# A change to a kernel

A Trainium2 kernel in raw Bass. Each change is traced through the code before it is run; then its result is given, and at the end why.

## The inputs

From the reference program:

~~~python
D_MODEL = 1024
BATCH = 1
SEQ = 512
DEPTH = 2
GRID_W = 64
CTX_LEN = 256
HEAD_DIM = 64
MIX_WIDTH = D_MODEL
ATT_WIDTH = MIX_WIDTH // 2
RET_WIDTH = MIX_WIDTH // 4
FOURIER_WIDTH = MIX_WIDTH - ATT_WIDTH - RET_WIDTH
ATT_Q_HEADS = ATT_WIDTH // HEAD_DIM
ATT_KV_HEADS = ATT_Q_HEADS // 4
ATT_GROUP = ATT_Q_HEADS // ATT_KV_HEADS
KV_WIDTH = ATT_KV_HEADS * HEAD_DIM
WINDOW = 128
BLOCK = 128
RET_HEADS = RET_WIDTH // HEAD_DIM
RET_CHUNK = 128
FOURIER_GROUPS = 4
FOURIER_DIM = FOURIER_WIDTH // FOURIER_GROUPS
PROJ_SIZES = (ATT_WIDTH, KV_WIDTH, KV_WIDTH, RET_WIDTH, RET_WIDTH, RET_WIDTH, RET_WIDTH, RET_WIDTH, FOURIER_WIDTH)
PROJ_WIDTH = ATT_WIDTH + 2 * KV_WIDTH + 5 * RET_WIDTH + FOURIER_WIDTH
D_FF = 4 * D_MODEL
N_MOD = 6
ROPE_BASE = 10000.0
EPS = 1e-6
NEG_INF = -1e30
kernel_name = 'hybrid_parallel_heads_dit_block'
_drawn_inputs = setup_inputs
def setup_inputs(seed: int = 0) -> dict:
    key = jax.random.key(seed)
    ks = jax.random.split(key, 20)
    f32 = jnp.float32
    def nrm(k, shape, scale):
        return jax.random.normal(k, shape, f32) * scale
    base_logit = jnp.asarray(np.log(2.0 ** (5 + np.arange(RET_HEADS)) - 1.0), f32)
    return {
        'x': nrm(ks[0], (BATCH, SEQ, D_MODEL), 1.0),
        'c': nrm(ks[1], (BATCH, D_MODEL), 1.0),
        'ctx': nrm(ks[2], (BATCH, CTX_LEN, D_MODEL), 1.0),
        'c_ctx': nrm(ks[3], (D_MODEL,), 1.0),
        'w_mod': nrm(ks[4], (DEPTH, D_MODEL, N_MOD * D_MODEL), 0.5 * D_MODEL ** -0.5),
        'b_mod': nrm(ks[5], (DEPTH, N_MOD * D_MODEL), 0.01),
        'norm1_g': 1.0 + nrm(ks[6], (DEPTH, D_MODEL), 0.01),
        'norm2_g': 1.0 + nrm(ks[7], (DEPTH, D_MODEL), 0.01),
        'w_in': nrm(ks[8], (DEPTH, D_MODEL, PROJ_WIDTH), D_MODEL ** -0.5),
        'w_out': nrm(ks[9], (DEPTH, MIX_WIDTH, D_MODEL), MIX_WIDTH ** -0.5),
        'q_norm_g': 1.0 + nrm(ks[10], (DEPTH, HEAD_DIM), 0.01),
        'k_norm_g': 1.0 + nrm(ks[11], (DEPTH, HEAD_DIM), 0.01),
        'attn_sink': nrm(ks[12], (DEPTH, ATT_Q_HEADS), 0.5),
        'ret_decay_logit': base_logit[None, None, :] + nrm(ks[13], (DEPTH, 2, RET_HEADS), 0.1),
        'ret_gn_g': 1.0 + nrm(ks[14], (DEPTH, RET_WIDTH), 0.01),
        'fourier_w': nrm(ks[15], (DEPTH, FOURIER_GROUPS, FOURIER_DIM, FOURIER_DIM), FOURIER_DIM ** -0.5),
        'w_ff1': nrm(ks[16], (DEPTH, D_MODEL, D_FF), D_MODEL ** -0.5),
        'w_ff2': nrm(ks[17], (DEPTH, D_FF, D_MODEL), D_FF ** -0.5),
    }
def setup_inputs(seed=0):
    import zlib
    import numpy as np
    out = dict(_drawn_inputs(seed))
    spreads = {}
    factors = {'norm1_g': 8.0,
     'norm2_g': 8.0,
     'q_norm_g': 8.0,
     'k_norm_g': 8.0,
     'attn_sink': 8.0,
     'ret_gn_g': 8.0}
    for name, (base, spread) in spreads.items():
        noise = np.random.default_rng([zlib.crc32(name.encode()), seed]).standard_normal(out[name].shape)
        drawn = base * np.exp(spread * noise) if base else spread * noise
        out[name] = jnp.asarray(drawn.astype(out[name].dtype))
    for name, factor in factors.items():
        out[name] = (out[name] * factor).astype(out[name].dtype)
    return out
~~~

## The kernel

This version passes the check below. Parts that the changes do not touch are left out, as marked.

~~~python
import concourse.bass as bass
from concourse import mybir
from contextlib import ExitStack
P = 128
D, DEPTH, LAT, CTX = 1024, 2, 512, 256
KT = D // P
NT, NL = (LAT + CTX) // P, LAT // P
COLS = LAT + CTX
HD = 64
PROJ = 2304
GROUPS = [(0, 512), (512, 512), (1024, 512), (1536, 512), (2048, 256)]
DFF = 4096
# ... lines 13 to 15 left out
UP, UO, UF = 18, 8, 64
UL = UP + UO + UF
NMOD = 48
# ... lines 19 to 28 stand in the diff
    for g, (_, n) in enumerate(GROUPS):
        for t in range(NT):
            if layer == DEPTH - 1 and t >= NL and g in (0, 3, 4):
# ... lines 32 to 34 left out
def build(nc, a):
    fp32, f32r, bf16 = mybir.dt.float32, mybir.dt.float32r, mybir.dt.bfloat16
    ALU, ACT, AX = mybir.AluOpType, mybir.ActivationFunctionType, mybir.AxisListType.X
    stack = ExitStack()
    def sb(name, shape, dt=fp32):
        return stack.enter_context(nc.sbuf_tensor(name, shape, dt))
    def overlay(*plans):
        got = []
        for n, plan in enumerate(plans):
            inner = ExitStack()
            target = stack if n == len(plans) - 1 else inner
            got.append([target.enter_context(nc.sbuf_tensor(*p)) for p in plan])
            inner.close()
# ... lines 48 to 54 stand in the diff
         ("modst", [P, NST, UE], fp32)],
        [("Zs", [P, 2, 2, LAT], fp32), ("Zc", [P, 2, 2, CTX], fp32)],
        [("SD", [P, 2, NT, 2, P], fp32)],
# ... lines 58 to 62 left out
    PG = [Pq, Pk, Pr, Pg, Pu]
    (Rt, Tb, Ab, sqb, macc), (outs,), (_, _, scr), (qT, kT, rqT, rkT) = overlay(
        [("Rt", [P, COLS], fp32), ("Tb", [P, 2, COLS], fp32), ("Ab", [P, 2, COLS], fp32), ("sqb", [P, 2, COLS], fp32),
         ("macc", [P, 2, 512], fp32)],
        [("outs", [P, NL, D], fp32)],
        [("skip_q", [P, 4, COLS], fp32), ("skip_k", [P, COLS], fp32), ("scr", [P, 3, 512], fp32)],
        [("qT", [P, 4, COLS], fp32), ("kT", [P, COLS], fp32), ("rqT", [P, 2, COLS], fp32), ("rkT", [P, 2, COLS], fp32)])
    raw = sb("raw", [P, 2, UE])
    modraw = sb("modraw", [P, 2, UE])
    Whi = sb("Whi", [P, 2, UE], f32r)
    Wlo = sb("Wlo", [P, 2, UE], f32r)
    ident = sb("ident", [P, P])
# ... lines 75 to 81 stand in the diff
    WCS = sb("WCS", [P, 2, 2, P])
    bmodT = sb("bmodT", [P, DEPTH, NMOD])
    parT = sb("parT", [P, 48])
# ... lines 85 to 99 stand in the diff
    srt = sb("srt", [P, NT, 10])
    mx = sb("mx", [P, 2])
    nm = sb("nm", [P, 2, 8])
# ... lines 103 to 109 stand in the diff
    psA, psB, psS = pb("psA", 1024), pb("psB", 1024), pb("psS", 1024)
    pair = [psA, psB]
    ps6, ps7 = pb("ps6", 512), pb("ps7", 512)
    tokbank = [psA[:, 0:512], psA[:, 512:1024], psB[:, 0:512], psB[:, 512:1024], psS[:, 0:512], psS[:, 512:1024]]
# ... lines 114 to 120 stand in the diff
    S = {n: stack.enter_context(nc.semaphore(n)) for n in names}
    raw_in = [stack.enter_context(nc.semaphore(f"raw_in{i}")) for i in range(2)]
    mod_in = [stack.enter_context(nc.semaphore(f"mod_in{i}")) for i in range(2)]
    modst_in = [stack.enter_context(nc.semaphore(f"modst_in{i}")) for i in range(NST)]
    evac_index, n = {}, 0
# ... lines 126 to 129 left out
    TT = [NT, NL]
    CW = [COLS, LAT]
# ... lines 132 to 134 left out
    HPOS = [0, 2, 1, 3]
# ... lines 136 to 139 left out
    TR_FIRST = [0, len(trs[0])]
    WALK = [[4, 5, 0, 1, 2, 3], [5, 4, 3, 2, 1, 0]]
# ... lines 142 to 146 left out
    ITEM_FIRST = [0, 8 * TT[0]]
    def band(b):
        if b >= NL:
# ... lines 150 to 155 stand in the diff
            return "unit_done", UP * l + j + 1
        j -= UP
# ... lines 158 to 176 left out
    def _(sp):
# ... lines 178 to 190 left out
        def proj_src(l, u):
            g, part = u // 4, u % 4
            c0, n = GROUPS[g]
# ... lines 194 to 196 left out
        def ff1_src(l, f):
            return a["w_ff1"][l].rearrange("(k p) n -> p k n", p=P)[:, :, bass.ds(f * P, P)]
# ... lines 199 to 204 stand in the diff
                    .then_inc(S["tmp_in"], 16)
        con = S["consts_in"]
        sp.dma_start(ident[:, :], a["table"][:, T_ID:T_ID + P]).then_inc(con, 16)
        sp.dma_start(rows[0:96, 0, :], a["b_mod"].rearrange("l (t p) -> (l t) p", p=P)).then_inc(con, 16)
        for i, nme in enumerate(("norm1_g", "norm2_g")):
            sp.dma_start(rows[16 * i:16 * i + 16, 1, :], a[nme].rearrange("l (t p) -> (l t) p", p=P)).then_inc(con, 16)
        sp.dma_start(rows[32:40, 1, :], a["c"].rearrange("o (t p) -> (o t) p", p=P)).then_inc(con, 16)
        sp.dma_start(rows[40:48, 1, :], a["c_ctx"].rearrange("(t p) -> t p", p=P)).then_inc(con, 16)
        def first_mod(w):
            if w >= NST:
                sp.wait_ge(S["mod_used"], w - NST + 1)
            sp.dma_start(modst[:, w % NST, :].rearrange("p (k n) -> p k n", k=2), mod_src(0, w // 4, w % 4)).then_inc(modst_in[w % NST], 16)
# ... lines 217 to 227 stand in the diff
        for t in range(NT):
            src = a["x"][0, t * P:(t + 1) * P, :] if t < NL else a["ctx"][0, (t - NL) * P:(t - NL + 1) * P, :]
            sp.dma_start(Xin[:, t, :], src).then_inc(S["x_in"], 16)
        for w in range(NST, 16):
            first_mod(w)
        for l in range(DEPTH):
# ... lines 234 to 246 left out
            if l == 0:
                w = DFT_FIRST[l] + NL
                m_load(w, w % 2, modraw[:, w % 2, :], a["dft_ctx"])
# ... lines 250 to 258 stand in the diff
                    slot = (uf + k) % 2
                    if k < 4:
# ... lines 261 to 263 left out
                    if mod:
                        slot = (MOD1 + k) % 2
# ... lines 266 to 271 stand in the diff
            for k in range(4):
                u = uf + 60 + k
                w_load(u, u % 2, r4(u % 2), ff2_src(l, NCHUNK - 1, k), False)
        for t in range(NL):
            sp.wait_ge(S["out_a"] if t % 2 == 0 else S["out_d"], t // 2 + 1)
            sp.dma_start(a["out"][0, t * P:(t + 1) * P, :], outs[:, t, :]).then_inc(S["stored"], 16)
        sp.wait_ge(S["stored"], 16 * NL)
    @blk.gpsimd
    def _(pool):
        nc.gpsimd.memset(WCS[:, :, :, :], 0.0).then_inc(S["pool_init"], 1)
        nc.gpsimd.memset(ones[:, :], 1.0 / D).then_inc(S["pool_init"], 1)
        nc.gpsimd.memset(epst[:, :], EPS).then_inc(S["pool_init"], 1)
        def low_parts(u0, u1):
            with pool.Fori(u0 // 2, u1 // 2) as i:
                for s in range(2):
                    pool.wait_ge(S["hi_done"], i * 2 + s + 1)
# ... lines 288 to 293 stand in the diff
        def hi(slot, round_, sem, value):
            act.wait_ge(raw_in[slot], round_ * 16 + 16)
            if sem is not None:
                act.wait_ge(S[sem], value)
            nc.scalar.activation(Whi[:, slot, :], raw[:, slot, :], ACT.Copy).then_inc(S["hi_done"], 1)
        def hi_static(u):
            if u < DEPTH * UL:
                sem, value = unit_through(u - 2) if u >= 2 else (None, 0)
                hi(u % 2, u // 2, sem, value)
        act_count = [0]
        def link(ins):
            ins.then_inc(S["act"], 1)
            act_count[0] += 1
            act.wait_ge(S["act"], act_count[0])
        def stat_squares(n, m, cols, ready, value):
# ... lines 309 to 312 left out
            nc.scalar.activation(sqb[:, m % 2, 0:cols], X[:, m, 0:cols], ACT.Square).then_inc(S["stat_sq"], 1)
        def norm(n, cols):
            act.wait_ge(S["stat_used"], 8 * n + 8)
            nc.scalar.activation(Rt[:, 0:cols], psS[:, 0:cols], ACT.Sqrt, bias=epst[:, 0:1]).then_inc(S["rt_sqrt"], 1)
            for k in range(KT):
# ... lines 318 to 338 stand in the diff
        for m in range(KT):
            act.wait_ge(S["xT_ready"], m + 1)
            nc.scalar.activation(X[:, m, :], pair[m % 2][:, 0:COLS], ACT.Copy).then_inc(S["x_ready"], 1)
# ... lines 342 to 346 left out
        for l in range(DEPTH):
# ... lines 348 to 351 left out
            for u in range(UP):
                last_of_group = (u % 4 == 3) if u < 16 else (u == 17)
                if last_of_group:
# ... lines 355 to 357 left out
                    for j, (gg, t, w) in enumerate(tiles):
                        if gg != g:
                            continue
                        sem, value = proj_signal(l, g, t)
# ... lines 362 to 375 left out
            for j, (kind, i) in enumerate(trs[l]):
                act.wait_ge(S["tr_ready"], TR_FIRST[l] + j + 1)
                src = pair[(TR_FIRST[l] + j) % 2]
                if kind == "q":
                    dst, src = qT[:, :, i * P:(i + 1) * P], src[:, 0:512].rearrange("p (a b) -> p a b", a=4)
                elif kind == "k":
                    dst, src = kT[:, :], src[:, 0:COLS]
                else:
                    dst, src = (rqT if kind == "rq" else rkT)[:, i, 0:CW[l]], src[:, 0:CW[l]]
                nc.scalar.activation(dst, src, ACT.Copy).then_inc(S["tr_evac"], 1)
            act.wait_ge(S["mod_used"], DFT_FIRST[l] + NL)
            nc.scalar.activation(Zs[:, 0, :, :].rearrange("p a b -> p (a b)"), psA[:, :], ACT.Copy).then_inc(S["za_evac"], 1)
            if l == 0:
                act.wait_ge(S["mod_used"], DFT_FIRST[0] + NL + 1)
                nc.scalar.activation(Zc[:, :, :, :].rearrange("p a b c -> p (a b c)"), psS[:, :], ACT.Copy).then_inc(S["zc_evac"], 1)
            act.wait_ge(S["y_ready"], 2 * l + 1)
            nc.scalar.activation(Ahi[:, 6:8, 0:LAT], psA[:, :].rearrange("p (a b) -> p a b", a=2), ACT.Copy).then_inc(S["y_hi"], 1)
# ... lines 393 to 406 stand in the diff
            def query_hi(b):
                if b >= 2:
# ... lines 409 to 414 left out
            for s in range(n_items + 5):
                if s < n_items:
# ... lines 417 to 426 left out
                    nc.scalar.activation(Pb[:, it % 2, 0:w], pair[it % 2][:, 0:w], ACT.Exp, bias=nm[:, q, h:h + 1],
                                         scale=HD ** -0.5, accum_out=den[:, q, h:h + 1]).then_inc(S["s_exp"], 1)
# ... lines 429 to 476 left out
    def _(dve):
        V = nc.vector
        counts = {}
        def link(ins, sem="dve"):
            counts[sem] = counts.get(sem, 0) + 1
            ins.then_inc(S[sem], 1)
            dve.wait_ge(S[sem], counts[sem])
        def bc(ap, axis, shape):
            return ap.unsqueeze(axis).to_broadcast(shape)
# ... lines 486 to 503 left out
        def mod_reduce(l, chunk, g):
            dve.wait_ge(S["modp_ready"], g + 1)
            for s, ps in ((0, ps6), (1, ps7)):
                V.tensor_reduce(modT[:, l, bass.ds(chunk * 4, 4), s], ps[:, :].rearrange("p (t k) -> p t k", t=4),
                                axis=AX, op=ALU.add).then_inc(S["mod_red"], 1)
# ... lines 509 to 515 left out
        def norm(l, k, cols):
# ... lines 517 to 522 left out
            for j in range(KT):
# ... lines 524 to 527 left out
                V.tensor_scalar(Ab[:, j % 2, 0:LAT], Tb[:, j % 2, 0:LAT], gs[:, l, k, j, 0:1],
                                modT[:, l, 24 * k + j, 0:1], ALU.mult, ALU.add).then_inc(S["a_full"], 1)
                if j:
# ... lines 531 to 538 stand in the diff
                    o = ropeg[:, :, 2 * i + 1, :].rearrange("p t (r f i) -> p t r f i", r=2, f=2)
                    s = rope[:, :, 1, :].rearrange("p t (r f i) -> p t r f i", r=2, f=2)
# ... lines 541 to 543 left out
            link(V.tensor_scalar(lgt[:, 0, 8:16], x, -1.0, None, ALU.mult))
            link(V.tensor_tensor(lgt[:, 0, 0:8], x, lgt[:, 0, 8:16], ALU.max), "prep_lg")
# ... lines 546 to 558 stand in the diff
                link(V.tensor_copy(WCS[q, :, :, 64 * s:64 * s + 64],
                                   ps7[q, 0:256].rearrange("p (a b c) -> p a b c", a=2, b=2)), "prep_wd")
# ... lines 561 to 587 left out
        for l in range(DEPTH):
# ... lines 589 to 617 left out
            def qk(t):
                for v, nh, c0, i, sem in ((Pq[:, t, :], 8, 0, 0, "q_ready"), (Pk[:, t, 0:P], 2, 8, 1, "k_ready")):
                    if i == 0 and t >= TT[l]:
                        continue
                    v3 = v.rearrange("p (h d) -> p h d", h=nh)
                    link(V.tensor_tensor(v3, v3, bc(srt[:, t, c0:c0 + nh], 2, [P, nh, HD]), ALU.mult))
# ... lines 624 to 630 stand in the diff
                dve.wait_ge(S["p_ready"], evac_index[l, 2, t])
                rotate(Pr[:, t, 0:256], 4, rope[:, t, 2, :], rope[:, t, 3, :], 1, "rk_ready")
# ... lines 633 to 651 left out
            dve.wait_ge(S["mod_used"], DFT_FIRST[l] + NL)
            V.tensor_copy(Zs[:, 1, :, :].rearrange("p a b -> p (a b)"), psB[:, :]).then_inc(S["zb_evac"], 1)
            dve.wait_ge(S["y_hi"], 2 * l + 1)
            V.tensor_tensor(Alo[:, 6:8, 0:LAT], psA[:, :].rearrange("p (a b) -> p a b", a=2), Ahi[:, 6:8, 0:LAT], ALU.subtract).then_inc(S["y_lo"], 1)
# ... lines 656 to 706 stand in the diff
                for half_ in range(2):
                    V.tensor_tensor(kl[64 * half_:64 * half_ + 64, g, :], kT[q, :], kh[q, g, :], ALU.subtract).then_inc(S["kq_lo"], 1)
            def query_lo(b):
                for g in range(2):
                    dve.wait_ge(S["qb_hi"], 2 * (l * NT + b) + g + 1)
# ... lines 712 to 793 left out
    def _(pe):
        mm = nc.tensor.matmul
        def tr(out, in_, n=P):
            return nc.tensor.transpose(out, in_, ident[0:n, 0:n])
# ... lines 798 to 804 left out
        def stats(n, m, splits):
            pe.wait_ge(S["stat_sq"], 8 * n + m + 1)
            for c0, w in splits:
# ... lines 808 to 819 stand in the diff
        maccs = [macc[:, :, :], Tb[:, :, 0:MCH]]
        mod_sums(3, 3, maccs[0])
        pe.wait_ge(S["x_in"], 16 * NT)
# ... lines 823 to 836 left out
        for l in range(DEPTH):
# ... lines 838 to 881 left out
            for j, (kind, i) in enumerate(trs[l]):
# ... lines 883 to 893 left out
                else:
                    pe.wait_ge(S["rq_ready"], tb[2] + NL)
                    pe.wait_ge(S["rk_ready"], tb[3] + NL)
                    for t in range(TT[l]):
                        src = Pk[:, t, 256 + i * P:256 + (i + 1) * P] if kind == "rq" else Pr[:, t, i * P:(i + 1) * P]
# ... lines 899 to 909 left out
            if l == 0:
                w = DFT_FIRST[0] + NL
                pe.wait_ge(mod_in[w % 2], 16 * ((w - 16) // 2 + 1))
                tab = modraw[:, w % 2, :].rearrange("p (s k n) -> p s k n", s=2, k=2)
                for s in range(2):
                    for c in range(2):
                        for k in range(2):
# ... lines 917 to 922 stand in the diff
            for c in range(2):
                for s in range(2):
                    last = mm(psA[:, c * 512:(c + 1) * 512], WCS[:, s, c, :], Zs[:, s, c, :], start=(s == 0), stop=(s == 1))
            last.then_inc(S["y_ready"], 1)
            if l == 0:
                pe.wait_ge(S["zc_evac"], 1)
                for c in range(2):
# ... lines 930 to 970 stand in the diff
            n_items = 8 * TT[l]
# ... lines 972 to 1041 left out
                tile(pair[u % 2], uu % 2, k8, Ahi, Alo, CW[l]).then_inc(S["lin_ready"], 1)
# ... lines 1043 to 1053 left out
                tile(pair[k % 2], uu % 2, k8, Ahi, Alo, CW[l], a_wait(2 * l + 1) if k == 0 else None).then_inc(S["lin_ready"], 1)
# ... lines 1055 to 1078 left out
                        tile(pair[k % 2], slot, k8, Ahi, Alo, CW[l]).then_inc(S["lin_ready"], 1)
# ... lines 1080 to 1098 left out
                    tile(pair[m % 2], uu % 2, offs, Hhi[:, 1], Hlo[:, 1], CW[l]).then_inc(S["lin_ready"], 1)
# ... lines 1100 to 1112 left out
def tables():
# ... lines 1114 to 1116 left out
    tab = np.zeros((P, TABLE), f)
    tab[:, T_ID:T_ID + P] = np.eye(P)
# ... lines 1119 to 1125 stand in the diff
        ang = (pos.astype(f)[:, None] * fr[None, :]).astype(f).astype(np.float64)
        return np.cos(ang), np.sin(ang)
# ... lines 1128 to 1133 left out
    t0 = tab[:, T_TMP:]
# ... lines 1135 to 1139 left out
    j = np.arange(HD)
    ang = 2 * np.pi * (np.outer(j, j) % HD) / HD
# ... lines 1142 to 1148 stand in the diff
    lat = dft(LAT).reshape(2, NL, P, LAT).transpose(1, 2, 0, 3).reshape(NL, P, 2 * LAT)
    ctx = dft(CTX).reshape(2, 2, P, CTX).transpose(2, 0, 1, 3).reshape(P, 4 * CTX)
# ... lines 1151 to 1169 left out
~~~

## The check

Each version is built for the chip and then run in the instruction-level simulator with its race detector on. The run must end, and the outputs must be finite and agree with the reference within bounds. A version can fail by a data race, a semaphore race, a deadlock, NaN or inf, wrong values, a read of memory that it has not written, or a refusal by the build. The simulator fills memory that was never written with NaN and refuses most reads of bytes that still belong to an earlier tile. The race detector takes semaphore waits and drains, with what follows from them, as order. Queue order serves between TensorE's matmuls and transposes, except in the row-tile case below; on another engine it does not order a compute instruction's write after an earlier compute instruction's read, whatever the distance. It also counts as data races, when nothing orders them, two engines on one PSUM bank and 32-partition quadrant, reads included; two matmuls from different row tiles of one tiling mode into one bank and quadrant; and two Pool instructions in which different Q7 cores both read or both write the same 16 partitions, the cores being counted from each operand's start partition. A wait on an engine's compute instruction covers its earlier compute instructions. Most reads of SBUF or PSUM bytes last written under another tensor's name are refused, padding included.

## Change 1, to the kernel above

~~~diff
--- before.py
+++ after.py
@@ -19,10 +19,10 @@
 MCH = 512
 NST = 5
 EPS = 1e-6
-T_ID, T_MPREV, T_MNEXT, T_BLOCK, T_ROPE = 0, 128, 256, 384, 512
+T_ID, T_MPREV, T_MNEXT, T_ROPE = 0, 128, 256, 384
 T_TMP = T_ROPE + NL * 256
-TMP_DPOS, TMP_DNEG, TMP_MPOS, TMP_MNEG, TMP_C, TMP_S, TMP_IDX = 0, 128, 256, 384, 512, 640, 768
-TMP_W = 772
+TMP_DPOS, TMP_DNEG, TMP_MPOS, TMP_MNEG, TMP_C, TMP_S, TMP_IDX, TMP_XI = 0, 128, 256, 384, 512, 640, 768, 772
+TMP_W = TMP_XI + 2 * P
 TABLE = T_TMP + TMP_W
 def proj_tiles(layer):
     out = []
@@ -48,7 +48,7 @@
         return got
     X = sb("X", [P, KT, COLS])
     (rs,), (Ahi, Alo) = overlay(
-        [("ret_scratch", [P, 6, 512], fp32)],
+        [("ret_scratch", [P, 18, 512], fp32)],
         [("Ahi", [P, KT, COLS], f32r), ("Alo", [P, KT, COLS], f32r)])
     (Xin, rows, maskf, modst), (Zs, Zc), (SD,), (Pb, PTs, AO, _, qs, kh, kl), (Hhi, Hlo, tmpt), (Pq, Pk, Pr, Pg, Pu) = overlay(
         [("Xin", [P, NT, D], fp32), ("rows", [P, 2, P], fp32), ("maskf", [P, 2, P], fp32),
@@ -75,7 +75,6 @@
     ones = sb("ones", [P, P])
     identb = sb("identb", [P, P], bf16)
     maskb = sb("maskb", [P, 2, P], bf16)
-    block = sb("blockmask", [P, P])
     rope = sb("rope", [P, NL, 4, HD])
     ropeg = sb("ropeg", [P, NL, 4, HD])
     decay = sb("decay", [P, 2, 4, P])
@@ -85,15 +84,15 @@
     csil = sb("csil", [P, KT, 2])
     modT = sb("modT", [P, DEPTH, NMOD, 2])
     gs = sb("gs", [P, DEPTH, 2, KT, 2])
-    qkg = sb("qkg", [P, DEPTH, 2, HD])
-    gng = sb("gng", [P, DEPTH, 256])
+    qkg = sb("qkg", [P, 2, HD])
+    gng = sb("gng", [P, 256])
     sinkb = sb("sinkb", [P, DEPTH, 8])
     nsink = sb("nsink", [P, DEPTH, 8])
     dlog = sb("dlog", [P, DEPTH, 8])
     lgt = sb("lgt", [P, 4, 16])
-    XI = sb("XI", [P, 2, 4])
+    XQ = sb("XQ", [P, 2, 2, P])
+    lgp = sb("lgp", [P, 2, 2])
     ZE = sb("ZE", [P, 2, 4])
-    CDa = sb("CDa", [P, 8])
     CD = sb("CD", [P, 2, 2])
     fw = tmpt[:, TMP_W:TMP_W + 2 * HD].rearrange("p (q d) -> p q d", q=2)
     ssq = sb("ssq", [P, NT, 10])
@@ -103,7 +102,7 @@
     den = sb("den", [P, 2, 8])
     esi = sb("esi", [P, 8])
     es = sb("es", [P, 8])
-    gst = sb("gst", [P, 4, 8])
+    gst = sb("gst", [P, 3, 4, 8])
     epst = sb("epst", [P, 1])
     def pb(name, n):
         return stack.enter_context(nc.psum_tensor(name, [P, n], fp32))
@@ -114,7 +113,7 @@
     names = """consts_in x_in tmp_in stored rows_T par_ready csil_ready mod_used mod_step modp_ready mod_red mod_evac xT_ready x_ready
         stat_sq stat_used rt_sqrt dve a_full a_hi a_ready hi_done lo_done unit_done proj_ready p_ready qk_var qk_sqrt
         q_ready k_ready rq_ready rk_ready tr_ready tr_evac za_evac zb_evac zc_evac y_ready y_hi y_lo
-        kz_ready kv_ready st_ready sc_ready md_ready ret_ready g_cent g_sq g_var g_sqrt ro_ready rT_ready rT_hi rT_lo
+        kz_ready kv_ready st_ready sc_ready md_ready sd_zero xq_ready gg_ready ret_ready g_cent g_sq g_gate g_var g_sqrt ro_ready rT_ready rT_hi rT_lo
         kq_hi kq_lo qb_hi qb_lo s_ready s_max s_exp pt_ready pt_evac pv_ready es_in es_out ao_ready aoT_ready aoT_hi aoT_lo
         lin_ready relu_done h_full h_hi h_lo resid_done prep_lg prep_e prep_act prep_w prep_wd out_T out_a out_d
         act pool_init mask_ready""".split()
@@ -150,6 +149,24 @@
             return [], None, None
         ks = list(range(max(0, b - 1), min(NL, b + 2)))
         return ks, (0 if b > 0 else None), (len(ks) - 1 if b < NL - 1 else None)
+    def kz_at(e):
+        return rs[:, e // 2, (e % 2) * 256:(e % 2) * 256 + 256]
+    def cent_at(t):
+        return rs[:, t % 3, :]
+    def sq_at(t):
+        return rs[:, 3 + t % 2, :]
+    def sum_at(t):
+        return rs[:, 5, (t % 2) * 256:(t % 2) * 256 + 256]
+    def xq_at(t):
+        return rs[:, 12 + t % 2, :]
+    def md_at(t, d):
+        return rs[:, 14 + 2 * (t % 2) + d, :]
+    def kv_at(e):
+        s = e % 8
+        t, c = ((ps6, s * 256) if s < 2 else (ps7, (s - 2) * 256) if s < 4 else (psS, (s - 4) * 256))
+        return t[:, c:c + 256]
+    NST_E = 2 * (NT - 1)
+    Q_TR = [TR_FIRST[l] + TT[l] + 3 for l in range(DEPTH)]
     def unit_through(u):
         l, j = u // UL, u % UL
         if j < UP:
@@ -199,6 +216,9 @@
         def ff2_src(l, c, o):
             return a["w_ff2"][l].rearrange("(k p) n -> p k n", p=P)[:, bass.ds(c * CHUNK, CHUNK), o * 256:(o + 1) * 256]
         def tmp_load(l):
+            for i, nme in enumerate(("q_norm_g", "k_norm_g")):
+                sp.dma_start(qkg[:, i, :], a[nme][l].partition_broadcast(P)).then_inc(S["tmp_in"], 16)
+            sp.dma_start(gng[:, :], a["ret_gn_g"][l].partition_broadcast(P)).then_inc(S["tmp_in"], 16)
             sp.dma_start(tmpt[:, 0:TMP_W], a["table"][:, T_TMP:TABLE]).then_inc(S["tmp_in"], 16)
             for pp in range(2):
                 sp.dma_start(fw[:, pp, :], a["fourier_w"][l, 2 * pp:2 * pp + 2].rearrange("g c d -> (g c) d"))\
@@ -217,11 +237,7 @@
         for w in range(NST):
             first_mod(w)
         sp.dma_start(maskf[:, :, :], a["table"][:, T_MPREV:T_MPREV + 2 * P].rearrange("p (a b) -> p a b", a=2)).then_inc(con, 16)
-        sp.dma_start(block[:, :], a["table"][:, T_BLOCK:T_BLOCK + P]).then_inc(con, 16)
         sp.dma_start(rope[:, :, :, :].rearrange("p a b c -> p (a b c)"), a["table"][:, T_ROPE:T_TMP]).then_inc(con, 16)
-        for i, nme in enumerate(("q_norm_g", "k_norm_g")):
-            sp.dma_start(qkg[:, :, i, :], a[nme].partition_broadcast(P)).then_inc(con, 16)
-        sp.dma_start(gng[:, :, :], a["ret_gn_g"].partition_broadcast(P)).then_inc(con, 16)
         sp.dma_start(sinkb[:, :, :], a["attn_sink"].partition_broadcast(P)).then_inc(con, 16)
         sp.dma_start(dlog[:, :, :], a["ret_decay_logit"].rearrange("l a h -> l (a h)").partition_broadcast(P)).then_inc(con, 16)
         tmp_load(0)
@@ -250,9 +266,6 @@
             for u in range(2, UO):
                 w_load(u0 + UP + u, (u0 + UP + u) % 2, r8((u0 + UP + u) % 2), wo[:, :, u * P:(u + 1) * P], False)
             uf = u0 + UP + UO
-            if l == 0:
-                sp.wait_ge(S["lin_ready"], UO)
-                tmp_load(1)
             def half(c, mod):
                 for k in range(8):
                     u = uf + 4 + c * 8 + k
@@ -266,6 +279,9 @@
                         m_load(MOD1 + c * 8 + k, slot, m2(slot), mod_src(1, c * 2 + k // 4, k % 4))
             for k in range(4):
                 w_load(uf + k, (uf + k) % 2, r8((uf + k) % 2), ff1_src(l, k), False)
+            if l == 0:
+                sp.wait_ge(S["lin_ready"], UO)
+                tmp_load(1)
             with sp.Fori(0, 6) as c:
                 half(c, l == 0)
             half(6, False)
@@ -288,6 +304,39 @@
                     nc.gpsimd.tensor_tensor(Wlo[:, s, :], raw[:, s, :], Whi[:, s, :], ALU.subtract).then_inc(S["lo_done"], 1)
         low_parts(0, UP + 2)
         for l in range(DEPTH):
+            pool.wait_ge(S["prep_act"], 15 * (l + 1))
+            pool.wait_ge(S["unit_done"], UP * (l + 1))
+            for j in range(NT - 1):
+                for d in range(2):
+                    t = WALK[d][j]
+                    e = 2 * j + d
+                    if t < NL:
+                        pool.wait_ge(S["rk_ready"], l * NL + t + 1)
+                    else:
+                        pool.wait_ge(S["p_ready"], evac_index[l, 2, t])
+                    nc.gpsimd.tensor_tensor(kz_at(e).rearrange("p (h d) -> p h d", h=4), Pr[:, t, 0:256].rearrange("p (h d) -> p h d", h=4),
+                                            ZE[:, d, :].unsqueeze(2).to_broadcast([P, 4, HD]), ALU.mult).then_inc(S["kz_ready"], 1)
+            def decayed_queries(t):
+                if t >= 2:
+                    pool.wait_ge(S["ret_ready"], l * NT + t - 1)
+                for d in range(2):
+                    nc.gpsimd.tensor_tensor(xq_at(t).rearrange("p (d q n) -> p d q n", d=2, q=2)[:, d], rqT[:, :, t * P:(t + 1) * P],
+                                            XQ[:, d, :, :], ALU.mult).then_inc(S["xq_ready"], 1)
+            pool.wait_ge(S["y_ready"], 2 * l + (2 if l == 0 else 1))
+            nc.gpsimd.memset(SD[:, :, :, :, :], 0.0).then_inc(S["sd_zero"], 1)
+            pool.wait_ge(S["tr_evac"], Q_TR[l])
+            decayed_queries(0)
+            decayed_queries(1)
+            for t in range(TT[l]):
+                pool.wait_ge(S["p_ready"], evac_index[l, 3, t])
+                nc.gpsimd.tensor_tensor(Pg[:, t, :].rearrange("p (d n) -> p d n", d=2), Pg[:, t, :].rearrange("p (d n) -> p d n", d=2),
+                                        gng[:, :].unsqueeze(1).to_broadcast([P, 2, 256]), ALU.mult).then_inc(S["gg_ready"], 1)
+            for t in range(TT[l]):
+                pool.wait_ge(S["g_sq"], l * NT + t + 1)
+                pool.wait_ge(S["gg_ready"], l * NT + t + 1)
+                nc.gpsimd.tensor_tensor(cent_at(t), cent_at(t), Pg[:, t, :], ALU.mult).then_inc(S["g_gate"], 1)
+                if t + 2 < TT[l]:
+                    decayed_queries(t + 2)
             low_parts(l * UL + UP + 2, min((l + 1) * UL + UP + 2, DEPTH * UL))
     @blk.scalar
     def _(act):
@@ -318,21 +367,20 @@
                 act.wait_ge(S["a_full"], 8 * n + k + 1)
                 nc.scalar.activation(Ahi[:, k, 0:cols], Ab[:, k % 2, 0:cols], ACT.Copy).then_inc(S["a_hi"], 1)
         def prep(l):
-            act.wait_ge(S["prep_lg"], 2 * l + 1)
+            act.wait_ge(S["prep_lg"], 4 * l + 1)
             link(nc.scalar.activation(lgt[:, 1, 0:8], lgt[:, 0, 0:8], ACT.Exp, scale=-1.0))
             nc.scalar.activation(lgt[:, 2, 0:8], lgt[:, 1, 0:8], ACT.Ln, bias=1.0).then_inc(S["prep_e"], 1)
-            act.wait_ge(S["prep_lg"], 2 * l + 2)
-            act.wait_ge(S["tmp_in"], 48 * (l + 1))
+            act.wait_ge(S["prep_lg"], 4 * l + 4)
+            act.wait_ge(S["tmp_in"], 96 * (l + 1))
             lg = lgt[:, 3, 0:8]
             for d in range(2):
                 dist = tmpt[:, (TMP_DPOS, TMP_DNEG)[d]:(TMP_DPOS, TMP_DNEG)[d] + P]
                 for h in range(4):
-                    last = nc.scalar.activation(decay[:, d, HPOS[h], :], dist, ACT.Exp, scale=lgt[:, 3, 4 * d + h:4 * d + h + 1])
-                    last.then_inc(S["prep_act"], 1)
-                i = TMP_IDX + 2 * d
-                nc.scalar.activation(XI[:, d, :], lg[:, 4 * d:4 * d + 4], ACT.Exp, scale=tmpt[:, i:i + 1]).then_inc(S["prep_act"], 1)
-                nc.scalar.activation(ZE[:, d, :], lg[:, 4 * d:4 * d + 4], ACT.Exp, scale=tmpt[:, i + 1:i + 2]).then_inc(S["prep_act"], 1)
-            nc.scalar.activation(CDa[:, :], lg, ACT.Exp, scale=128.0).then_inc(S["prep_act"], 1)
+                    nc.scalar.activation(decay[:, d, HPOS[h], :], dist, ACT.Exp, scale=lgt[:, 3, 4 * d + h:4 * d + h + 1]).then_inc(S["prep_act"], 1)
+                nc.scalar.activation(ZE[:, d, :], lg[:, 4 * d:4 * d + 4], ACT.Exp, scale=tmpt[:, TMP_IDX + d:TMP_IDX + d + 1]).then_inc(S["prep_act"], 1)
+                for q in range(2):
+                    nc.scalar.activation(XQ[:, d, q, :], tmpt[:, TMP_XI + d * P:TMP_XI + (d + 1) * P], ACT.Exp, scale=lgp[:, d, q:q + 1]).then_inc(S["prep_act"], 1)
+            nc.scalar.activation(CD[:, :, :], lgp[:, :, :], ACT.Exp, scale=float(P)).then_inc(S["prep_act"], 1)
         act.wait_ge(S["pool_init"], 3)
         act.wait_ge(S["par_ready"], 2)
         nc.scalar.activation(csil[:, :, :], parT[:, 32:48].rearrange("p (s k) -> p k s", s=2), ACT.Silu).then_inc(S["csil_ready"], 1)
@@ -393,14 +441,21 @@
             if l == 0:
                 act.wait_ge(S["y_ready"], 2)
                 nc.scalar.activation(Ahi[:, 6:8, LAT:COLS], psB[:, 0:512].rearrange("p (a b) -> p a b", a=2), ACT.Copy).then_inc(S["y_hi"], 1)
-            for j in range(TT[l]):
-                r = l * NT + j
-                act.wait_ge(S["g_cent"], r + 1)
-                nc.scalar.activation(rs[:, 4, :], rs[:, 3, :], ACT.Square).then_inc(S["g_sq"], 1)
-                act.wait_ge(S["g_var"], r + 1)
-                nc.scalar.activation(gst[:, 2, :], gst[:, 1, :], ACT.Sqrt).then_inc(S["g_sqrt"], 1)
-                act.wait_ge(S["rT_ready"], r + 1)
-                nc.scalar.activation(Ahi[:, 4:6, j * P:(j + 1) * P], ps7[:, 0:256].rearrange("p (a b) -> p a b", a=2), ACT.Copy).then_inc(S["rT_hi"], 1)
+            for s in range(TT[l] + 4):
+                if 1 <= s < TT[l] + 1:
+                    t, r = s - 1, l * NT + s - 1
+                    act.wait_ge(S["g_cent"], r + 1)
+                    if t >= 2:
+                        act.wait_ge(S["g_var"], r - 1)
+                    nc.scalar.activation(sq_at(t), cent_at(t), ACT.Square).then_inc(S["g_sq"], 1)
+                if 2 <= s < TT[l] + 2:
+                    t, r = s - 2, l * NT + s - 2
+                    act.wait_ge(S["g_var"], r + 1)
+                    nc.scalar.activation(gst[:, t % 3, 2, :], gst[:, t % 3, 1, :], ACT.Sqrt).then_inc(S["g_sqrt"], 1)
+                if s >= 4:
+                    t, r = s - 4, l * NT + s - 4
+                    act.wait_ge(S["rT_ready"], r + 1)
+                    nc.scalar.activation(Ahi[:, 4:6, t * P:(t + 1) * P], (ps6, ps7)[t % 2][:, 0:256].rearrange("p (a b) -> p a b", a=2), ACT.Copy).then_inc(S["rT_hi"], 1)
             for g in range(2):
                 for half_ in range(2):
                     nc.scalar.activation(kh[64 * half_:64 * half_ + 64, g, :], kT[64 * g:64 * g + 64, :], ACT.Copy).then_inc(S["kq_hi"], 1)
@@ -531,8 +586,9 @@
                     low(j - 1)
             low(KT - 1)
         def prep(l):
+            dve.wait_ge(S["tmp_in"], 96 * (l + 1))
             for i in range(2):
-                g = qkg[:, l, i, :]
+                g = qkg[:, i, :]
                 link(V.tensor_tensor(ropeg[:, :, 2 * i, :], rope[:, :, 0, :], bc(g, 1, [P, NL, HD]), ALU.mult))
                 for f in range(2):
                     gsw = g.rearrange("p (r f i) -> p r f i", r=2, f=2)[:, :, 1 - f, :]
@@ -546,13 +602,13 @@
             link(V.tensor_scalar(lgt[:, 3, 8:16], x, 0.0, None, ALU.min))
             dve.wait_ge(S["prep_e"], l + 1)
             link(V.tensor_tensor(lgt[:, 3, 0:8], lgt[:, 3, 8:16], lgt[:, 2, 0:8], ALU.subtract), "prep_lg")
-            dve.wait_ge(S["prep_act"], 13 * (l + 1))
+            for s in range(2):
+                src = lgt[64 * s:64 * s + 64, 3, 0:8].rearrange("p (d q s) -> p d q s", d=2, s=2)
+                link(V.tensor_copy(lgp[64 * s:64 * s + 64, :, :], src[:, :, :, s]), "prep_lg")
+            dve.wait_ge(S["prep_act"], 15 * (l + 1))
             for d in range(2):
                 m = tmpt[:, (TMP_MPOS, TMP_MNEG)[d]:(TMP_MPOS, TMP_MNEG)[d] + P]
                 link(V.tensor_tensor(decay[:, d, :, :], decay[:, d, :, :], bc(m, 1, [P, 4, P]), ALU.mult))
-            for s in range(2):
-                src = CDa[64 * s:64 * s + 64, :].rearrange("p (d q s) -> p d q s", d=2, s=2)
-                link(V.tensor_copy(CD[64 * s:64 * s + 64, :, :], src[:, :, :, s]))
             dve.wait_ge(S["prep_w"], l + 1)
             for s in range(2):
                 q = slice(64 * s, 64 * s + 64)
@@ -624,7 +680,7 @@
                     if t < NL:
                         rotate(v, nh, ropeg[:, t, 2 * i, :], ropeg[:, t, 2 * i + 1, :], 2, sem)
                     else:
-                        link(V.tensor_tensor(v3, v3, bc(qkg[:, l, i, :], 1, [P, nh, HD]), ALU.mult), sem)
+                        link(V.tensor_tensor(v3, v3, bc(qkg[:, i, :], 1, [P, nh, HD]), ALU.mult), sem)
             def rq(t):
                 rotate(Pk[:, t, 256:512], 4, rope[:, t, 2, :], rope[:, t, 3, :], 1, "rq_ready")
             def rk(t):
@@ -656,51 +712,59 @@
             if l == 0:
                 dve.wait_ge(S["y_hi"], 2)
                 V.tensor_tensor(Alo[:, 6:8, LAT:COLS], psB[:, 0:512].rearrange("p (a b) -> p a b", a=2), Ahi[:, 6:8, LAT:COLS], ALU.subtract).then_inc(S["y_lo"], 1)
-            for d in range(2):
-                link(V.memset(SD[:, d, 0, :, :], 0.0), "st_ready")
-            for j in range(NT - 1):
-                for d in range(2):
-                    t = WALK[d][j]
-                    e = (l * (NT - 1) + j) * 2 + d
-                    if t >= NL:
-                        dve.wait_ge(S["p_ready"], evac_index[l, 2, t])
-                    k3 = Pr[:, t, 0:256].rearrange("p (h d) -> p h d", h=4)
-                    if e >= 1:
-                        dve.wait_ge(S["kv_ready"], e)
-                    link(V.tensor_tensor(rs[:, 0, 0:256].rearrange("p (h d) -> p h d", h=4), k3, bc(ZE[:, d, :], 2, [P, 4, HD]), ALU.mult), "kz_ready")
-                    dve.wait_ge(S["kv_ready"], e + 1)
-                    link(V.tensor_tensor(rs[:, 1, 0:256].rearrange("p (a b) -> p a b", a=2), ps7[:, 0:256].rearrange("p (a b) -> p a b", a=2), bc(block[:, :], 1, [P, 2, P]), ALU.mult))
+            dve.wait_ge(S["sd_zero"], l + 1)
+            for e in range(NST_E):
+                j, d = e // 2, e % 2
+                before = l * NST_E * 4 + 4 * (e - 1)
+                if e >= 2:
+                    dve.wait_ge(S["st_ready"], before)
+                dve.wait_ge(S["kv_ready"], l * NST_E + e + 1)
+                kv = kv_at(e)
+                for s in range(2):
                     for q in range(2):
-                        link(V.scalar_tensor_tensor(out=SD[:, d, j + 1, q, :], in0=SD[:, d, j, q, :], scalar=CD[:, d, q:q + 1],
-                                                    in1=rs[:, 1, q * P:(q + 1) * P], op0=ALU.mult, op1=ALU.add), "st_ready")
-            for t in range(TT[l]):
-                r = l * NT + t
-                dve.wait_ge(S["sc_ready"], r + 1)
-                for d in range(2):
-                    link(V.tensor_tensor(rs[:, 1 + d, :].rearrange("p (s n) -> p s n", s=2), psA[:, :].rearrange("p (s n) -> p s n", s=2)[:, :, 0:256],
-                                         decay[:, d, :, :].rearrange("p (s q) n -> p s (q n)", s=2), ALU.mult), "md_ready")
-                dve.wait_ge(S["ret_ready"], 2 * r + 1)
-                link(V.tensor_tensor(rs[:, 3, :].rearrange("p (h d) -> p h d", h=8), psS[:, 0:512].rearrange("p (h d) -> p h d", h=8),
-                                     bc(XI[:, :, :].rearrange("p a b -> p (a b)"), 2, [P, 8, HD]), ALU.mult))
-                dve.wait_ge(S["ret_ready"], 2 * r + 2)
-                link(V.tensor_tensor(rs[:, 3, :], rs[:, 3, :], psS[:, 512:1024], ALU.add), "ro_ready")
-                o3 = rs[:, 3, :].rearrange("p (h d) -> p h d", h=8)
-                link(V.reduce_sum(gst[:, 0, :], o3, axis=AX))
-                link(V.tensor_scalar(gst[:, 0, :], gst[:, 0, :], -1.0 / HD, None, ALU.mult))
-                link(V.tensor_tensor(o3, o3, bc(gst[:, 0, :], 2, [P, 8, HD]), ALU.add), "g_cent")
-                dve.wait_ge(S["g_sq"], r + 1)
-                link(V.reduce_sum(gst[:, 1, :], rs[:, 4, :].rearrange("p (h d) -> p h d", h=8), axis=AX))
-                link(V.tensor_scalar(gst[:, 1, :], gst[:, 1, :], 1.0 / HD, EPS, ALU.mult, ALU.add), "g_var")
-                link(V.tensor_tensor(Pg[:, t, :].rearrange("p (d n) -> p d n", d=2), Pg[:, t, :].rearrange("p (d n) -> p d n", d=2),
-                                     bc(gng[:, l, :], 1, [P, 2, 256]), ALU.mult))
-                link(V.tensor_tensor(rs[:, 3, :], rs[:, 3, :], Pg[:, t, :], ALU.mult))
-                dve.wait_ge(S["g_sqrt"], r + 1)
-                link(V.reciprocal(gst[:, 3, :], gst[:, 2, :]))
-                link(V.tensor_tensor(o3, o3, bc(gst[:, 3, :], 2, [P, 8, HD]), ALU.mult))
-                link(V.tensor_tensor(rs[:, 5, 0:256], rs[:, 3, 0:256], rs[:, 3, 256:512], ALU.add), "ro_ready")
-                dve.wait_ge(S["rT_hi"], r + 1)
-                V.tensor_tensor(Alo[:, 4:6, t * P:(t + 1) * P], ps7[:, 0:256].rearrange("p (a b) -> p a b", a=2),
-                                Ahi[:, 4:6, t * P:(t + 1) * P], ALU.subtract).then_inc(S["rT_lo"], 1)
+                        rows_, cols_ = slice(64 * s, 64 * s + 64), slice(64 * s, 64 * s + 64)
+                        V.scalar_tensor_tensor(out=SD[rows_, d, j + 1, q, cols_], in0=SD[rows_, d, j, q, cols_], scalar=CD[rows_, d, q:q + 1],
+                                               in1=kv[rows_, q * P + 64 * s:q * P + 64 * s + 64], op0=ALU.mult, op1=ALU.add)\
+                            .then_inc(S["st_ready"], 1)
+            for s in range(TT[l] + 4):
+                if s < TT[l]:
+                    t, r = s, l * NT + s
+                    dve.wait_ge(S["sc_ready"], r + 1)
+                    if t >= 2:
+                        dve.wait_ge(S["ret_ready"], r - 1)
+                    for d in range(2):
+                        V.tensor_tensor(md_at(t, d).rearrange("p (s n) -> p s n", s=2), pair[t % 2][:, :].rearrange("p (s n) -> p s n", s=2)[:, :, 0:256],
+                                        decay[:, d, :, :].rearrange("p (s q) n -> p s (q n)", s=2), ALU.mult).then_inc(S["md_ready"], 1)
+                if 1 <= s < TT[l] + 1:
+                    t, r = s - 1, l * NT + s - 1
+                    g = gst[:, t % 3]
+                    o3 = psS[:, (t % 2) * 512:(t % 2) * 512 + 512].rearrange("p (h d) -> p h d", h=8)
+                    dve.wait_ge(S["ret_ready"], r + 1)
+                    link(V.reduce_sum(g[:, 0, :], o3, axis=AX))
+                    link(V.tensor_scalar(g[:, 0, :], g[:, 0, :], -1.0 / HD, None, ALU.mult))
+                    V.tensor_tensor(cent_at(t).rearrange("p (h d) -> p h d", h=8), o3, bc(g[:, 0, :], 2, [P, 8, HD]), ALU.add).then_inc(S["g_cent"], 1)
+                if 2 <= s < TT[l] + 2:
+                    t, r = s - 2, l * NT + s - 2
+                    g = gst[:, t % 3]
+                    dve.wait_ge(S["g_sq"], r + 1)
+                    link(V.reduce_sum(g[:, 1, :], sq_at(t).rearrange("p (h d) -> p h d", h=8), axis=AX))
+                    V.tensor_scalar(g[:, 1, :], g[:, 1, :], 1.0 / HD, EPS, ALU.mult, ALU.add).then_inc(S["g_var"], 1)
+                if 3 <= s < TT[l] + 3:
+                    t, r = s - 3, l * NT + s - 3
+                    g = gst[:, t % 3]
+                    dve.wait_ge(S["g_sqrt"], r + 1)
+                    link(V.reciprocal(g[:, 3, :], g[:, 2, :]))
+                    dve.wait_ge(S["g_gate"], r + 1)
+                    c3 = cent_at(t).rearrange("p (h d) -> p h d", h=8)
+                    link(V.tensor_tensor(c3, c3, bc(g[:, 3, :], 2, [P, 8, HD]), ALU.mult))
+                    if t >= 2:
+                        dve.wait_ge(S["rT_ready"], r - 1)
+                    V.tensor_tensor(sum_at(t), cent_at(t)[:, 0:256], cent_at(t)[:, 256:512], ALU.add).then_inc(S["ro_ready"], 1)
+                if s >= 4:
+                    t, r = s - 4, l * NT + s - 4
+                    dve.wait_ge(S["rT_hi"], r + 1)
+                    V.tensor_tensor(Alo[:, 4:6, t * P:(t + 1) * P], (ps6, ps7)[t % 2][:, 0:256].rearrange("p (a b) -> p a b", a=2),
+                                    Ahi[:, 4:6, t * P:(t + 1) * P], ALU.subtract).then_inc(S["rT_lo"], 1)
             for g in range(2):
                 dve.wait_ge(S["kq_hi"], 4 * l + 2 * g + 2)
                 q = slice(64 * g, 64 * g + 64)
@@ -808,12 +872,12 @@
                 last = mm(psS[:, c0:c0 + w], ones[:, :], sqb[:, m % 2, c0:c0 + w], start=(m == 0), stop=(m == KT - 1))
             last.then_inc(S["stat_used"], 1)
         def fourier_weights(l):
-            pe.wait_ge(S["tmp_in"], 48 * (l + 1))
+            pe.wait_ge(S["tmp_in"], 96 * (l + 1))
             for s in range(2):
                 for q in range(2):
                     last = mm(ps7[:, (2 * s + q) * HD:(2 * s + q + 1) * HD], tmpt[:, TMP_C + s * P:TMP_C + (s + 1) * P], fw[:, q, :], start=True, stop=True)
             last.then_inc(S["prep_w"], 1)
-        pe.wait_ge(S["consts_in"], 14 * 16)
+        pe.wait_ge(S["consts_in"], 10 * 16)
         tr(ps7[:, 0:96], rows[0:96, 0, :], 96).then_inc(S["rows_T"], 1)
         tr(ps7[:, 96:144], rows[0:48, 1, :], 48).then_inc(S["rows_T"], 1)
         pe.wait_ge(S["par_ready"], 2)
@@ -917,6 +981,18 @@
                             last = mm(psS[:, s * 512 + c * 256:s * 512 + (c + 1) * 256], Pu[:, NL + k, c * P:(c + 1) * P], tab[:, s, k, :],
                                       start=(k == 0), stop=(k == 1))
                 last.then_inc(S["mod_used"], 1)
+            def key_values(e0, e1):
+                for e in range(e0, e1):
+                    t = WALK[e % 2][e // 2]
+                    pe.wait_ge(S["kz_ready"], l * NST_E + e + 1)
+                    if e >= 8:
+                        pe.wait_ge(S["st_ready"], 4 * (l * NST_E + e - 7))
+                    for q in range(2):
+                        last = mm(kv_at(e)[:, q * P:(q + 1) * P], kz_at(e)[:, q * P:(q + 1) * P], Pr[:, t, 256 + q * P:256 + (q + 1) * P], start=True, stop=True)
+                    last.then_inc(S["kv_ready"], 1)
+            if l == 0:
+                pe.wait_ge(S["mod_evac"], 12)
+            key_values(0, 4)
             pe.wait_ge(S["za_evac"], l + 1)
             pe.wait_ge(S["zb_evac"], l + 1)
             pe.wait_ge(S["prep_wd"], 2 * l + 2)
@@ -930,41 +1006,44 @@
                     for s in range(2):
                         last = mm(psB[:, c * 256:(c + 1) * 256], WCS[:, s, c, :], Zc[:, s, c, :], start=(s == 0), stop=(s == 1))
                 last.then_inc(S["y_ready"], 1)
-            for j in range(NT - 1):
-                for d in range(2):
-                    t = WALK[d][j]
-                    e = (l * (NT - 1) + j) * 2 + d
-                    pe.wait_ge(S["kz_ready"], e + 1)
+            key_values(4, NST_E)
+            pe.wait_ge(S["st_ready"], (l + 1) * 4 * NST_E)
+            pe.wait_ge(S["y_lo"], 2 * l + (2 if l == 0 else 1))
+            for s in range(TT[l] + 4):
+                if s < TT[l]:
+                    t, r = s, l * NT + s
+                    tc = slice(t * P, (t + 1) * P)
+                    if t >= 2:
+                        pe.wait_ge(S["md_ready"], 2 * (r - 1))
+                    for h in range(4):
+                        q = slice(64 * (h % 2), 64 * (h % 2) + 64)
+                        c0 = 512 * (h % 2) + P * (h // 2)
+                        last = mm(pair[t % 2][:, c0:c0 + P], rkT[q, h // 2, tc], rqT[q, h // 2, tc], start=True, stop=True)
+                    last.then_inc(S["sc_ready"], 1)
+                    pe.wait_ge(S["xq_ready"], 2 * r + 2)
+                    if t >= 2:
+                        pe.wait_ge(S["g_cent"], r - 1)
+                    for d in range(2):
+                        for q in range(2):
+                            c0 = (t % 2) * 512 + d * 256 + q * P
+                            mm(psS[:, c0:c0 + P], xq_at(t)[:, (2 * d + q) * P:(2 * d + q + 1) * P], SD[:, d, WALK[d].index(t), q, :], start=True, stop=False)
+                if 1 <= s < TT[l] + 1:
+                    t, r = s - 1, l * NT + s - 1
+                    pe.wait_ge(S["md_ready"], 2 * r + 2)
+                    for d in range(2):
+                        for h in range(4):
+                            c0 = (t % 2) * 512 + d * 256 + h * HD
+                            last = mm(psS[:, c0:c0 + HD], md_at(t, d)[:, HPOS[h] * P:(HPOS[h] + 1) * P], Pr[:, t, 256 + h * HD:256 + (h + 1) * HD],
+                                      start=False, stop=True)
+                    last.then_inc(S["ret_ready"], 1)
+                if s >= 4:
+                    t, r = s - 4, l * NT + s - 4
+                    pe.wait_ge(S["ro_ready"], r + 1)
+                    if t >= 2:
+                        pe.wait_ge(S["rT_lo"], r - 1)
                     for q in range(2):
-                        last = mm(ps7[:, q * P:(q + 1) * P], rs[:, 0, q * P:(q + 1) * P], Pr[:, t, 256 + q * P:256 + (q + 1) * P], start=True, stop=True)
-                    last.then_inc(S["kv_ready"], 1)
-            pe.wait_ge(S["st_ready"], (l + 1) * (2 + 4 * (NT - 1)))
-            for t in range(TT[l]):
-                r = l * NT + t
-                if r >= 1:
-                    pe.wait_ge(S["md_ready"], 2 * r)
-                tc = slice(t * P, (t + 1) * P)
-                for h in range(4):
-                    q = slice(64 * (h % 2), 64 * (h % 2) + 64)
-                    c0 = 512 * (h % 2) + P * (h // 2)
-                    last = mm(psA[:, c0:c0 + P], rkT[q, h // 2, tc], rqT[q, h // 2, tc], start=True, stop=True)
-                last.then_inc(S["sc_ready"], 1)
-                if r >= 1:
-                    pe.wait_ge(S["ro_ready"], 2 * r)
-                for d in range(2):
-                    for q in range(2):
-                        last = mm(psS[:, d * 256 + q * P:d * 256 + (q + 1) * P], rqT[:, q, tc], SD[:, d, WALK[d].index(t), q, :], start=True, stop=True)
-                last.then_inc(S["ret_ready"], 1)
-                for d in range(2):
-                    pe.wait_ge(S["md_ready"], 2 * r + d + 1)
-                    for h in range(4):
-                        c0 = 512 + d * 256 + h * HD
-                        last = mm(psS[:, c0:c0 + HD], rs[:, 1 + d, HPOS[h] * P:(HPOS[h] + 1) * P], Pr[:, t, 256 + h * HD:256 + (h + 1) * HD], start=True, stop=True)
-                last.then_inc(S["ret_ready"], 1)
-                pe.wait_ge(S["ro_ready"], 2 * r + 2)
-                for q in range(2):
-                    last = tr(ps7[:, q * P:(q + 1) * P], rs[:, 5, q * P:(q + 1) * P])
-                last.then_inc(S["rT_ready"], 1)
+                        last = tr((ps6, ps7)[t % 2][:, q * P:(q + 1) * P], sum_at(t)[:, q * P:(q + 1) * P])
+                    last.then_inc(S["rT_ready"], 1)
             pe.wait_ge(S["rT_lo"], l * NT + TT[l])
             pe.wait_ge(S["y_lo"], 2 * l + (2 if l == 0 else 1))
             pe.wait_ge(S["kq_lo"], 4 * l + 4)
@@ -1119,7 +1198,6 @@
     q, k = i[:, None], i[None, :]
     tab[:, T_MPREV:T_MPREV + P] = np.where(k >= q, 0.0, -1e30)
     tab[:, T_MNEXT:T_MNEXT + P] = np.where(k <= q, 0.0, -1e30)
-    tab[:, T_BLOCK:T_BLOCK + P] = (i[:, None] // HD == i[None, :] // HD)
     tok = np.arange(LAT)
     def cs(pos, half):
         fr = (f(10000.0) ** (-np.arange(half, dtype=f) / f(half))).astype(f)
@@ -1142,7 +1220,8 @@
     for s, m in enumerate((np.cos(ang), -np.sin(ang))):
         for b in range(2):
             t0[b * HD:(b + 1) * HD, TMP_C + s * P + b * HD:TMP_C + s * P + (b + 1) * HD] = m
-    t0[:, TMP_IDX:TMP_IDX + 4] = np.stack([i + 1, P - 1 - i, P - i, i], 1)
+    t0[:, TMP_IDX:TMP_IDX + 2] = np.stack([P - 1 - i, i], 1)
+    t0[:, TMP_XI:TMP_XI + 2 * P] = np.concatenate([i + 1, P - i])[None]
     def dft(n):
         w = 2 * np.pi * (np.outer(np.arange(n), np.arange(n)) % n) / n
         return (np.stack([np.cos(w), np.sin(w)]) / np.sqrt(n * HD)).astype(f)
~~~

### Trace

1. The diff in order.
 - Table: T_BLOCK goes, TMP_XI arrives, TMP_W grows from 772 to 1028.
 - `ret_scratch` grows from 6 to 18 rows of 512; `blockmask`, XI and CDa go; qkg and gng become per-layer; XQ, lgp and a deeper gst arrive.
 - Semaphores sd_zero, xq_ready, gg_ready and g_gate are added.
 - Helpers place kz, cent, sq, sum, xq and md in `rs`, and kv in ps6, ps7 and psS.
 - SP: `tmp_load` takes three more DMAs and moves after four `w_load`s; four constant DMAs go.
 - Pool takes kz, the decayed queries, the SD memset and the gate products.
 - ACT: prep changes and the retention loop is pipelined.
 - DVE: lgp copies, quadrant state updates, a pipelined loop.
 - PE: `key_values` is split around the Y matmuls; the inter and intra products share one psS bank.

2. Counts. `tmp_load` now has 2+1+1+2 = 6 DMAs, so 96 per layer, matching `96 * (l + 1)`. The constants drop block, two qkg and gng: 14 becomes 10, matching `10 * 16`. prep_act gets 2*(4+1+2)+1 = 15, as waited. prep_lg gets 1+1+2 = 4 per layer; ACT waits for `4 * l + 1` and `4 * l + 4`. All agree.

3. Decay values. `TMP_IDX` holds P-1-i and i, the old ZE columns. XQ is exp(lgp*(n+1)) for d=0 and exp(lgp*(P-n)) for d=1. lgp row 64s+x, column q, holds head 2q+s, the layout of rqT. CD is exp(128*lgp). The values match the removed XI and CDa.

4. Do per-layer qkg and gng get overwritten too early? `sp.wait_ge(S["lin_ready"], UO)` precedes `tmp_load(1)`. The output projection needs retention and attention finished; gng's Pool reads reach it through gg_ready and g_gate, and qkg's reads are earlier DVE work. Pool's first gng read in a layer follows prep_act, which follows tmp_in. Closed.

5. Does the larger `rs` hit live Ahi or Alo? Ahi is 8*768 = 6144 elements, so rs rows 0 to 11 lie in Ahi and rows 12 to 17 in Alo rows 0 to 3. Y uses Ahi 6:8, rs rows 9 to 11. rT uses Ahi 4:6, rs rows 6 to 8. The helpers use rows 0 to 5 and 12 to 17 only. Alo 4:6 starts at 6144+3072 = 9216, just past rs. kz occupies rows 0 to 4; cent and sq reuse them after ret_ready, behind every key_values matmul on PE. This closes.

6. SD. Pool's memset waits for `y_ready`, so the PE reads of Zs, Zc and Pq are over. DVE waits for sd_zero before its first update, and every byte, off-diagonal blocks included, is written under the name SD. For e >= 2 DVE waits for `l * NST_E * 4 + 4 * (e - 1)`, which covers e-2, the previous step of that direction. Closed.

7. kv banks. `kv_at` gives e=0 and 1 the two halves of ps6, e=2 and 3 those of ps7, e=4 and 5 those of psS's first bank (512 fp32 is one 2 KiB bank), e=6 and 7 the second, and e=8 and 9 ps6 again. Can PE write one half while DVE reads the other? The Trainium skill's PSUM page says that two engines on one bank and quadrant collide even at disjoint columns.
 For e=0 to 3: `key_values(0, 4)` precedes the Y matmuls, sd_zero follows y_ready, and DVE starts after sd_zero. Ordered.

8. e=4 and 5. After y_ready PE runs `key_values(4, NST_E)`. For e=5 it waits only for `kz_ready` at l*10+6, which Pool has issued without regard to DVE's state updates; `if e >= 8` does not apply. It writes psS columns 256 to 511, all 128 partitions. DVE at e=4 waits for `kv_ready` at l*10+5, posted by the e=4 matmul alone, then reads psS columns 0 to 255 on the same quadrants. No DVE wait covers kv_ready l*10+6 and no PE wait before e=5's write covers DVE's e=4. The write and the read of one bank are unordered. The pair e=6 and 7 has the same form.

9. e=8. PE waits for `st_ready` at `4 * (l * NST_E + e - 7)`, which for l=0 is 4: only e=0's four updates. It then writes ps6 columns 0 to 255. DVE may still be reading e=1 from ps6 columns 256 to 511, whose updates reach st_ready only at 8. So that wait protects the reused half but not its bank neighbour. At e=9 the wait is for 8, which does not cover DVE's read of e=8, in the same bank. Layer 1 repeats all of this.

10. Retention accumulation. For one t, four inter matmuls with `start=True` write the columns d*256 + q*128 of a single psS bank. By the same PSUM page, a first matmul clears the written bits of the whole bank on its quadrants. After (d,q) = (1,1) only columns 384 to 511 keep their bits. The intra matmuls use `start=False`: into columns 0 to 383 they find clear bits and overwrite, dropping the inter product of six of the eight direction-head blocks. Only d=1, heads 2 and 3, accumulate. With finite data this gives wrong values, and it too is certain, but later in the run.

11. Remaining places. md waits for ret_ready r-1 before reusing its slot, and PE's scores wait for md_ready 2(r-1) before rewriting the pair. The inter matmuls wait for g_cent r-1, so DVE has finished with that psS bank. cent at t%3 is rewritten for t+3 in a pass after its sum for t. The rT banks alternate ps6 and ps7 behind rT_lo r-1. The Pool gate product waits for both g_sq and gg_ready. Pool touches only SBUF. No cycle appears: Pool's decayed query t+2 needs ret_ready for t, which PE posts without that query.

12. Two faults stand. The bank pairs in key_values (e=4 against 5, e=6 against 7, and e=8 against 1 and 9) have no ordering edge on any schedule and come first in layer 0. The cleared written bits corrupt the retention sums afterwards. The forecast is a data race on a PSUM bank, with wrong values next in line.

Verdict before the run: it fails with a data race (chance of passing: 4 in 100).

### Result

The version failed with a data race.

~~~text
PsumBankConflict: PSUM bank conflict (core 0): PE WRITE(ps6) and the earlier DVE READ(ps6) both use PSUM bank 6, partitions 0-31, and nothing orders them: the earlier instruction is DVE instruction #419 and engine PE is only synchronized with DVE instructions through #417.
Prior Instruction I-3397 : DVE TensorScalarPtr out=[dt.float32@SD_set+1920:[[3072, 64], [1, 64]]] in=[dt.float32@SD_set+1664:[[3072, 64], [1, 64]], dt.float32@CD_set+3:[[4, 64], [1, 1]], dt.float32@ps6_set+384:[[512, 64], [1, 64]]] op0=AluOpType.mult reverse0=False op1=AluOpType.add reverse1=False apply_transpose=False is_tensor_scalar_addr=False is_scalar_tensor_tensor=True is_tensor_tensor_scan=False negate_second_output=False  update:S[st_ready]++1
Current Instruction I-6830 :  PE Matmult wait:S[st_ready]>=4 out=[dt.float32@ps6_set:[[512, 128], [1, 128]]] in=[dt.float32@Pr_set+1280:[[3072, 128], [1, 128]], dt.float32@ret_scratch_set+2048:[[9216, 128], [1, 128]]] start_tensor_calc=True stop_tensor_calc=True tile_size=(128, 128) tile_position=(0, 0) 
~~~

## Trying a fix

Step 9 found this: PE's e=8 write to ps6, behind st_ready>=4 (DVE #417), meets e=1's read at ps6+384 (#419). Steps 8 and 10 name the remaining slips. A repair can order whole banks, pair by pair, and start each retention bank once.

~~~diff
--- before.py
+++ after.py
@@ -719,5 +719,5 @@
                 if e >= 2:
                     dve.wait_ge(S["st_ready"], before)
-                dve.wait_ge(S["kv_ready"], l * NST_E + e + 1)
+                dve.wait_ge(S["kv_ready"], l * NST_E + (e | 1) + 1)
                 kv = kv_at(e)
                 for s in range(2):
@@ -987,5 +987,5 @@
                     pe.wait_ge(S["kz_ready"], l * NST_E + e + 1)
                     if e >= 8:
-                        pe.wait_ge(S["st_ready"], 4 * (l * NST_E + e - 7))
+                        pe.wait_ge(S["st_ready"], 4 * (l * NST_E + (e | 1) - 7))
                     for q in range(2):
                         last = mm(kv_at(e)[:, q * P:(q + 1) * P], kz_at(e)[:, q * P:(q + 1) * P], Pr[:, t, 256 + q * P:256 + (q + 1) * P], start=True, stop=True)
@@ -1027,5 +1027,5 @@
                         for q in range(2):
                             c0 = (t % 2) * 512 + d * 256 + q * P
-                            mm(psS[:, c0:c0 + P], xq_at(t)[:, (2 * d + q) * P:(2 * d + q + 1) * P], SD[:, d, WALK[d].index(t), q, :], start=True, stop=False)
+                            mm(psS[:, c0:c0 + P], xq_at(t)[:, (2 * d + q) * P:(2 * d + q + 1) * P], SD[:, d, WALK[d].index(t), q, :], start=(d == 0 and q == 0), stop=False)
                 if 1 <= s < TT[l] + 1:
                     t, r = s - 1, l * NT + s - 1
~~~

DVE now reads a bank only after both halves are written, and PE rewrites ps6 only after eight updates, covering e=0 and e=1. No wait cycle follows, since PE posts e=1 before needing any update. One start per psS bank leaves the other columns' bits clear, so those inter products overwrite and the intra products add. The remaining risk is an ordering fault in left-out lines that the early stop hid. Chance of passing: 82 in 100.

The patched version stopped with an error in the simulator.

~~~text
RuntimeError: I-6858: start=False matmul into psS outside an open accumulation group in that PSUM bank (none started, already stopped, or the data belongs to another group): missing start=True?
~~~

### A second try, on top of the first

The conflict on ps6 is gone; the first try's cause held, but its retention patch fell short. The message names I-6858, a `start=False` matmul into psS with no open accumulation group in its bank; it prints no columns. The four inter products now share one group per bank, opened by (d,q) = (0,0) and left open by `stop=False`. All eight intra matmuls carry `start=False, stop=True`, a line of change 1. The first, d=0 and h=0, therefore closes the group, and the second continues one already stopped; I-6858 is likely that second one. The repair keeps the group open until the bank's last matmul, d=1 and h=3, and stops only there. The next tile's inter products open their group in psS's other bank.

~~~diff
--- before.py
+++ after.py
@@ -1035,5 +1035,5 @@
                             c0 = (t % 2) * 512 + d * 256 + h * HD
                             last = mm(psS[:, c0:c0 + HD], md_at(t, d)[:, HPOS[h] * P:(HPOS[h] + 1) * P], Pr[:, t, 256 + h * HD:256 + (h + 1) * HD],
-                                      start=False, stop=True)
+                                      start=False, stop=(d == 1 and h == 3))
                     last.then_inc(S["ret_ready"], 1)
                 if s >= 4:
~~~

Each psS bank now runs one group of twelve matmuls: one start, no stop until the twelfth, whose ret_ready increment releases DVE. Every intra matmul finds its columns already written by an inter product, so it adds. The next group in that bank starts behind g_cent for tile r-2. No semaphore count changes. The risk left is a later fault in attention or layer 1 that neither run reached. Chance of passing: 83 in 100.

The patched version passed the check.

The run confirms the three edits of the first try and the new stop together; none was tested alone, and the patched version was not run on a chip. They cure the bank ordering and the accumulation, giving up PE's writes to one half of a bank while DVE reads the other. "Steps 8 and 10 name the remaining slips" is false: neither names the early `stop=True`. Nor did the remaining risk lie only in left-out lines, as the first try has it: that stop stands in a printed line of change 1.

## Why change 1 failed

The deciding rule, from the check and the Trainium skill's PSUM page, is bank × quadrant: disjoint columns do not help. In the earlier kernel DVE itself produced kz after its previous ps7 read, and PE waited for it.

The second fault is in the accumulation. By the same page a first matmul clears the written bits of its whole bank on the quadrants that it writes, so column ranges of one bank and quadrant that are open together may have only one start between them. In this kernel the simulator further asks that each `start=False` matmul fall inside a group still open in its bank, so the stop belongs on the last matmul; on trn2 the page reports no observable effect of that flag, so the second try's edit by itself only satisfies the simulator, and the first try's three edits are what cure the faults that a chip would meet. Before the change the inter and intra products had separate banks, every matmul started and stopped its own group, and DVE added the two.

A run on a chip would be harmed if the accesses overlap: the page describes an error and wrong data.

The trace in hindsight. The forecast was right, and step 9 decided it. Step 8 is too broad in "No DVE wait covers kv_ready l*10+6": DVE's own wait at e=5 reaches exactly that value, but only after e=4's reads, so the race it describes still stands in the code. The result reports e=8 against e=1; the pairs 4/5, 6/7 and 8/9 are not named, and the patched version orders them too. Step 10's bit clearing was not run to a result in the failing version: the first try already changed the starts. Its run then stopped on the group, a point that step 10 passes over although it deals with the same matmuls. So "wrong values next in line" in step 12 is not borne out for the check: change 1 did not reach these matmuls, and the first try's message shows that the simulator stops with an error on a matmul outside an open group, before any outputs are compared.

To carry over. When two results share a PSUM bank and quadrant and another engine reads them, check that every write there is ordered, before or after, with every read of either result. Where several sums are open at once in one bank and quadrant, check also that no matmul after the first one there starts and, for the simulator, that only the last one stops.
